# A change to a kernel

A Trainium2 kernel in Tile. Each change is traced through the code before it is run; then its result is given, and at the end why.

## The inputs

From the reference program:

~~~python
D_MODEL = 1024
BATCH = 1
SEQ = 512
DEPTH = 1
N_HEADS_A = 8
HEAD_DIM = 64
WIDTH_A = N_HEADS_A * HEAD_DIM
KV_RANK = 128
IDX_HEADS = 8
IDX_DIM = 64
TOPK_MAX = 256
N_HEADS_B = 8
WIDTH_B = N_HEADS_B * HEAD_DIM
BLOCK_Q = 128
N_BUCKETS = 32
MAX_EXACT = N_BUCKETS // 2
MAX_DISTANCE = 128
ATTN_SCALE = HEAD_DIM ** -0.5
IDX_SCALE = (IDX_HEADS ** -0.5) * (IDX_DIM ** -0.5)
N_GROUPS = 4
EXPERTS_PER_GROUP = 8
N_EXPERTS = N_GROUPS * EXPERTS_PER_GROUP
D_EXPERT = 256
TOP_K_INNER = 2
PLE_DIM = 256
EPS = 1e-6
_COLS = [
    ("q_a", WIDTH_A),
    ("c_kv", KV_RANK),
    ("q_idx", IDX_HEADS * IDX_DIM),
    ("k_idx", IDX_DIM),
    ("w_idx", IDX_HEADS),
    ("qkv_b", 3 * WIDTH_B),
    ("gate_a", D_MODEL),
    ("gate_b", D_MODEL),
]
IN_COLS = sum(c for _, c in _COLS)
kernel_name = "hybrid_dsa_stickbreak_hmoe_block"
_drawn_inputs = setup_inputs
def setup_inputs(seed: int = 0) -> dict:
    key = jax.random.key(seed)
    ks = jax.random.split(key, 24)
    f32 = jnp.float32
    def nrm(k, shape, fan_in):
        return jax.random.normal(k, shape, f32) * (fan_in ** -0.5)
    def gain(k, shape):
        return 1.0 + 0.05 * jax.random.normal(k, shape, f32)
    return {
        "x": jax.random.normal(ks[0], (BATCH, SEQ, D_MODEL), f32),
        "p": jax.random.normal(ks[1], (DEPTH, BATCH, SEQ, PLE_DIM), f32),
        "attn_norm": gain(ks[2], (DEPTH, D_MODEL)),
        "w_in": nrm(ks[3], (DEPTH, D_MODEL, IN_COLS), D_MODEL),
        "kv_norm": gain(ks[4], (DEPTH, KV_RANK)),
        "w_uk": nrm(ks[5], (DEPTH, N_HEADS_A, KV_RANK, HEAD_DIM), KV_RANK),
        "w_uv": nrm(ks[6], (DEPTH, N_HEADS_A, KV_RANK, HEAD_DIM), KV_RANK),
        "rel_bias": 0.5 * jax.random.normal(ks[7], (N_BUCKETS, N_HEADS_A), f32),
        "w_branch_a": nrm(ks[8], (DEPTH, WIDTH_A, D_MODEL), WIDTH_A),
        "w_branch_b": nrm(ks[9], (DEPTH, WIDTH_B, D_MODEL), WIDTH_B),
        "w_out": nrm(ks[10], (DEPTH, D_MODEL, D_MODEL), D_MODEL),
        "ffn_norm": gain(ks[11], (DEPTH, D_MODEL)),
        "w_r1": nrm(ks[12], (DEPTH, D_MODEL, N_GROUPS), D_MODEL),
        "b_r1": 0.01 * jax.random.normal(ks[13], (DEPTH, N_GROUPS), f32),
        "w_r2": nrm(ks[14], (DEPTH, N_GROUPS, D_MODEL, EXPERTS_PER_GROUP), D_MODEL),
        "b_r2": 0.01 * jax.random.normal(ks[15], (DEPTH, N_GROUPS, EXPERTS_PER_GROUP), f32),
        "w_gate": nrm(ks[16], (DEPTH, N_EXPERTS, D_MODEL, D_EXPERT), D_MODEL),
        "w_up": nrm(ks[17], (DEPTH, N_EXPERTS, D_MODEL, D_EXPERT), D_MODEL),
        "w_down": nrm(ks[18], (DEPTH, N_EXPERTS, D_EXPERT, D_MODEL), D_EXPERT),
        "ple_norm": gain(ks[19], (DEPTH, D_MODEL)),
        "w_ple_gate": nrm(ks[20], (DEPTH, D_MODEL, D_MODEL), D_MODEL),
        "w_ple": nrm(ks[21], (DEPTH, PLE_DIM, D_MODEL), PLE_DIM),
        "final_norm": gain(ks[22], (D_MODEL,)),
    }
def setup_inputs(seed=0):
    import zlib
    import numpy as np
    out = dict(_drawn_inputs(seed))
    spreads = {}
    factors = {'kv_norm': 3.131, 'b_r1': 8.0, 'b_r2': 6.96, 'ple_norm': 18.36}
    for name, (base, spread) in spreads.items():
        noise = np.random.default_rng([zlib.crc32(name.encode()), seed]).standard_normal(out[name].shape)
        drawn = base * np.exp(spread * noise) if base else spread * noise
        out[name] = jnp.asarray(drawn.astype(out[name].dtype))
    for name, factor in factors.items():
        out[name] = (out[name] * factor).astype(out[name].dtype)
    return out
~~~

## The kernel

This version passes the check below. Parts that the changes do not touch are left out, as marked.

~~~python
import math
from contextlib import ExitStack
import numpy as np
import concourse.bass as bass
import concourse.tile as tile
from concourse import mybir
from concourse._compat import with_exitstack
F32 = mybir.dt.float32
F32R = mybir.dt.float32r
I32 = mybir.dt.int32
AF = mybir.ActivationFunctionType
ALU = mybir.AluOpType
AX = mybir.AxisListType
PSUM = bass.MemoryType.PSUM
DRAM = bass.MemoryType.DRAM
PAR = dict(DEPTH=3, WPG=13, LP=8, PT=11, LA=1, T5S=0, T5L=2, ENG=('PE',), TMP=18, TMH=6, WRAW=3, RND=[3, 3, 3, 3, 4], TURN=2, ZF=[3, 6, 10, 14, 18, 22, 25, 29], SD=3, UA=17, NORM='dve', EV='mix', SL2='dve')
P = 128
S = 512
D = 1024
NT = S // P
KD = D // P
H = 8
# ... lines 23 to 28 stand in the diff
C_QA, C_CKV, C_QI, C_KI, C_WI = 0, 512, 640, 1152, 1216
C_QB, C_KB, C_VB, C_GA = 1224, 1736, 2248, 2760
def host_consts():
    c = np.zeros((P, 1280), np.float32)
    i = np.arange(P)
    c[:, 0:128] = np.eye(P)
    c[:, 128:256] = -(i[:, None] >= i[None, :]).astype(np.float32)
    c[:, 256:384] = (i[:, None] < i[None, :]).astype(np.float32)
    c[:, 384:896] = np.arange(512)[None, :]
    d = np.maximum(255 - np.arange(384), 0)
    big = 16 + np.floor(np.log(np.maximum(d, 1) / 16.0) / math.log(8.0) * 16 + 1e-9).astype(np.int64)
    bucket = np.where(d < 16, d, np.minimum(big, 31))
    c[:32, 896:1280] = (np.arange(32)[:, None] == bucket[None, :])
    return c
@with_exitstack
def hybrid_layer_kernel(ctx: ExitStack, tc: tile.TileContext, x, p, attn_norm, w_in, kv_norm, w_uk, w_uv,
                        rel_bias, w_branch_a, w_branch_b, w_out, ffn_norm, w_r1, b_r1, w_r2, b_r2,
                        w_gate, w_up, w_down, ple_norm, w_ple_gate, w_ple, final_norm, cst, out, dbg=None):
    nc = tc.nc
    dbg = dbg or {}
# ... lines 49 to 55 stand in the diff
        turn[key] += 1
        return bank(first + turn[key] % n, name)
    def pj(name):
        return rotate("pj", 0, 2, name)
    def at(name):
        return rotate("at", 2, 5, name)
    def aa(name):
        return rotate("aa", 5, 2, name)
    def ov(name):
        return bank(7, name)
    def mm3(o, lhs, rhs, first=True, last=True):
        nc.tensor.matmul(o, lhs[0], rhs[0], start=first, stop=False)
        nc.tensor.matmul(o, lhs[0], rhs[1], start=False, stop=False)
        nc.tensor.matmul(o, lhs[1], rhs[0], start=False, stop=last)
    V = nc.vector
    def pin(made):
        traced = list(nc.cur_bb.bb.instructions)
        at_ = next(i for i in reversed(range(len(traced))) if traced[i] is made.ins)
        prev = next((i for i in reversed(traced[:at_]) if i.engine == made.ins.engine
                     and not isinstance(i, mybir.InstRegisterMove)), None)
        if prev is not None:
            tc.add_manual_dep(made.ins, prev.name,
                              mybir.DependencyInfo(mybir.DependencyClass.NoSync, mybir.DependencyReason.DATA))
        return made
    nc.scalar.preload_act_table_set("natural_log_exp_and_others")
    xin = tc.alloc_tile_pool(name="xin", bufs=4, side="right")
    xs = []
    for t in range(NT):
        xt = xin.tile([P, D], F32, name="xt")
        nc.sync.dma_start(xt, x[0, t * P:(t + 1) * P, :])
        xs.append(xt)
    cst_sb = cp.tile([P, 640], F32, name="cst_sb")
    nc.scalar.dma_start(cst_sb[:, 0:128], cst[:, 0:128])
    norms = cp.tile([32, P], F32, name="norms")
# ... lines 90 to 96 left out
    iota_f = cst_sb[:, 128:256]
    relb = cp.tile([32, H], F32, name="relb")
    negones = cp.tile([P, P], F32R, name="negones")
    V.memset(negones.bitcast(F32), -1.0)
    mhalf = cp.tile([P, 1], F32, name="mhalf")
    V.memset(mhalf, -0.5)
    gains = cp.tile([P, 32], F32, name="gains")
    negtri, strict_r, ones_r = [cp.tile([P, P], F32R, name=n) for n in ("negtri", "strict_r", "ones_r")]
    V.memset(ones_r.bitcast(F32), 1.0)
    def rstd_of(ss, dst, n, hold=lambda made: made):
        hold(V.tensor_scalar(dst, ss, 1.0 / n, EPS, op0=ALU.mult, op1=ALU.add))
        hold(nc.gpsimd.tensor_tensor(dst, dst, mhalf.to_broadcast([P, dst.shape[1]]), op=ALU.pow))
    def split(hi, lo, raw, on="act", gain=None, hold=lambda made: made):
        if on == "pool":
            hold(nc.gpsimd.tensor_scalar(hi, raw, 1.0 if gain is None else gain, 1.0, op0=ALU.mult, op1=ALU.mult))
# ... lines 112 to 115 left out
        else:
            hold(V.scalar_tensor_tensor(lo, raw, gain, hi.bitcast(F32), op0=ALU.mult, op1=ALU.subtract))
    res = tc.alloc_tile_pool(name="res", bufs=1, reuse_waits="tile")
    prj = tc.alloc_tile_pool(name="prj", bufs=1, reuse_waits="tile")
    wpool = tc.alloc_tile_pool(name="wpool", bufs=1, reuse_waits="tile")
# ... lines 121 to 130 left out
    for f in FILLS:
# ... lines 132 to 134 left out
        elif kind == "uv":
            plan[f] = [(j * S, (j + 1) * S, dict(k=H), src[0].rearrange("h c d -> c h d"))
                       for j, src in enumerate((w_uk, w_uv))]
# ... lines 138 to 140 left out
    for c in range(4):
        for b, src in ((1, w_branch_b), (0, w_branch_a)):
            plan["br", b, c] = [(0, 1024, dict(k=4), src[0, :, c * 256:(c + 1) * 256].rearrange("(k p) c -> p k c", p=P))]
    for nh in range(2):
# ... lines 145 to 151 left out
    def w_load():
# ... lines 153 to 155 left out
        for lo_, hi_, kw, src in plan[key]:
            nc.sync.dma_start(raw[:, lo_:hi_].rearrange("p (k c) -> p k c", **kw), src)
        w_raw[key] = raw
    def w_split():
# ... lines 160 to 171 left out
        split(hi[:, :n], lo[:, :n], raw[:, :n], on="pool", **(dict(hold=pin) if w_pos[1] <= 2 else {}))
# ... lines 173 to 182 left out
    gp_ = bank(1, "gains_ps")
    nc.tensor.transpose(gp_[:, :32], norms, ident[:32, :32])
    ss = cp.tile([P, 4], F32, name="ss1")
    for t in range(NT):
        xt = xs[t]
        junk = xin.tile([P, D], F32, tag="junk", name="junk", bufs=1)
        nc.scalar.activation(junk, xt, AF.Square, accum_out=ss[:, t:t + 1])
        rstd_of(ss[:, t:t + 1], ss[:, t:t + 1], D, pin)
        pin(V.tensor_scalar(xt, xt, ss[:, t:t + 1], None, op0=ALU.mult))
    pin(V.tensor_copy(gains, gp_[:, :32]))
# ... lines 193 to 196 left out
    kp = pj("kidx_ps")
    tps = [bank(b, "xT_ps") for b in (2, 3, 4, 5, 6, 7, 0)]
# ... lines 199 to 204 left out
    def split_x(k):
        turn_x(NT - 1, k)
        split(hT[0][:, k, :], hT[1][:, k, :], tps[k], gain=gains[:, k:k + 1], hold=pin)
    def key_index(k):
        mm3(kp[:72], [w[:, k, :] for w in wki], [a[:, k, :] for a in hT], first=k == 0, last=k == KD - 1)
# ... lines 210 to 215 left out
    tps.append(bank(2, "xT_ps"))
# ... lines 217 to 221 left out
    xin.release()
    def proj_fm(key, dst, t0=0):
        w = take(key)
        for k in range(KD):
            mm3(dst[:, t0:], (w[0][:, k, :], w[1][:, k, :]), (hT[0][:, k, t0:], hT[1][:, k, t0:]),
                first=k == 0, last=k == KD - 1)
    att = tc.alloc_tile_pool(name="att", bufs=1)
# ... lines 229 to 235 left out
    def stack_q(src, r0, t0=0):
        q = att.tile([P, S], F32R, tag="qs", bufs=4, name="qs")
        o0 = 64 - r0
        nc.scalar.activation(q[r0:r0 + 64, t0:], src[r0:r0 + 64, t0:], AF.Copy)
        V.tensor_sub(q[o0:o0 + 64, t0:], src[r0:r0 + 64, t0:], q[r0:r0 + 64, t0:].bitcast(F32))
        return q
    def stack_k(src, r0):
        k = att.tile([P, 2, S], F32R, tag="ks", bufs=3, name="ks")
        o0 = 64 - r0
        nc.scalar.activation(k[r0:r0 + 64, 0], src[r0:r0 + 64], AF.Copy)
        nc.scalar.activation(k[o0:o0 + 64, 0], src[r0:r0 + 64], AF.Copy)
        V.tensor_sub(k[r0:r0 + 64, 1], src[r0:r0 + 64], k[r0:r0 + 64, 0].bitcast(F32))
        V.tensor_sub(k[o0:o0 + 64, 1], src[r0:r0 + 64], k[r0:r0 + 64, 0].bitcast(F32))
# ... lines 249 to 254 left out
    nc.scalar.activation(strict_r, tri[:, 128:256], AF.Copy)
# ... lines 256 to 260 left out
    def idx_proj(c):
        qp = pj("qidx_ps")
        proj_fm(("qi", c), qp, P)
        return [stack_q(qp, 64 * hh, P) for hh in range(2)]
    def idx_score(c, qs):
        for hh in range(2):
            h = 2 * c + hh
            for qb in range(1, 4):
                n = (qb + 1) * P
                sp = at("idx_ps")
# ... lines 271 to 274 left out
                if h == 0:
                    V.tensor_scalar(work[qb], r[:, :n], widx[:, qb, h:h + 1], None, op0=ALU.mult)
                else:
                    V.scalar_tensor_tensor(work[qb], r[:, :n], widx[:, qb, h:h + 1], work[qb],
                                           op0=ALU.mult, op1=ALU.add)
    late = {}
    def f_t5():
        rv = pj("rv_ps")
# ... lines 283 to 285 left out
        rv_d = late["rv_d"] = dr.tile([H, P * 384], F32, name="rv_d")
        nc.sync.dma_start(rv_d.rearrange("h (r m) -> h r m", m=384),
                          rvs[:H, None, :384].to_broadcast([H, P, 384]))
    def f_t5_load():
        rv_d = late["rv_d"]
        t5 = late["t5"] = att.tile([P, H, 256], F32, name="t5")
        nc.sync.dma_start(t5, bass.AP(tensor=rv_d.tensor, offset=rv_d.offset + 127,
                                      ap=[[383, P], [P * 384, H], [1, 256]]))
    def index_weights():
        wp = pj("widx_ps")
        for t in range(NT):
            nc.tensor.transpose(wp[:, t * H:(t + 1) * H], widxT[64:72, t * P:(t + 1) * P], ident[64:72, 64:72])
        V.tensor_scalar(widx.rearrange("p t h -> p (t h)"), wp[:, :NT * H], (H ** -0.5) * (HD ** -0.5), None, op0=ALU.mult)
# ... lines 299 to 306 left out
    nc.gpsimd.affine_select(work[0], work[0], pattern=[[-1, P]], compare_op=ALU.is_ge, fill=NEG, base=0,
                            channel_multiplier=1)
    def topk_rounds():
        for qb in range(1, 4):
            w = work[qb]
            d = w[:, qb * P:(qb + 1) * P]
            pin(nc.gpsimd.affine_select(
                d, d, pattern=[[-1, P]], compare_op=ALU.is_ge, fill=MASKED, base=0, channel_multiplier=1))
            for i in range(N_SEL // 8):
                top8 = att.tile([P, 8], F32, tag="top8", name="top8", bufs=2)
                pin(V.max(top8, w))
                V.match_replace(w, top8, w, TAKEN)
                if i == N_SEL // 8 - 1:
                    V.tensor_scalar(w, w, -3.3e38, NEG, op0=ALU.is_gt, op1=ALU.mult)
# ... lines 321 to 326 left out
    def fill(f):
        kind, i = f
        if kind in ("kb", "qb", "qa"):
            tag, sc = ("kpl", 1.0) if kind == "kb" else ("qpl", HD ** -0.5)
            pp = pj(kind + "_ps")
# ... lines 332 to 335 left out
        elif kind == "v":
            c, kh = i // 2, i % 2
            if i == 0:
                late["vb"] = att.tile([P, NT, S], F32, tag="v", bufs=2, name="vb")
            if kh == 0:
                late["vp"] = [pj("v_ps") for _ in range(2)]
            vp, vb = late["vp"], late["vb"]
            w = take(f, 4)
            for t in range(NT):
                o = vp[t // 2][:, (t % 2) * 256:(t % 2 + 1) * 256]
                for k in range(4):
                    hk = [a[:, 4 * kh + k, t * P:(t + 1) * P] for a in hT]
                    s_, l_ = kh == 0 and k == 0 and t % 2 == 0, kh == 1 and k == 3 and t % 2 == 1
                    nc.tensor.matmul(o, hk[0], w[0][:, k, :], start=s_, stop=False, skip_group_check=True)
                    nc.tensor.matmul(o, hk[0], w[1][:, k, :], start=False, stop=False, skip_group_check=True)
                    nc.tensor.matmul(o, hk[1], w[0][:, k, :], start=False, stop=l_, skip_group_check=True)
# ... lines 352 to 354 left out
        elif kind == "ckv":
            cps = pj("ckv_ps")
            proj_fm(f, cps)
            sq = late["sq"] = tmp("sq")
            nc.scalar.activation(sq, cps, AF.Square)
            cT = late["cT"] = tmp("cT")
            V.tensor_scalar(cT, cps, gains[:, 16:17], None, op0=ALU.mult)
        elif kind == "uv":
            uhi, ulo = take(f, 2)
            uk = late["uk"] = att.tile([P, 2, S], F32R, name="uk")
            V.tensor_copy(uk[:, 0], uhi[:, 0])
            V.tensor_copy(uk[:, 1], ulo[:, 0])
            va = late["va"] = att.tile([P, NT, S], F32, tag="v", bufs=2, name="va")
            for t in range(NT):
                vp = pj("va_ps")
                mm3(vp, [c[:, t * P:(t + 1) * P] for c in late["cs"]], (uhi[:, 1], ulo[:, 1]))
                nc.scalar.activation(va[:, t, :], vp, AF.Copy)
        else:
            gp = pj("gate_ps")
# ... lines 374 to 377 left out
    def ckv_norm():
        sps = pj("css_ps")
        for t in range(NT):
            nc.tensor.matmul(sps[:, t:t + 1], late["sq"][:, t * P:(t + 1) * P], ones_r.bitcast(F32)[:, 0:1], start=True, stop=True)
        rc = late["rc"] = att.tile([P, NT], F32, name="rc")
        rstd_of(sps[:, :NT], rc, P)
    def ckv_scale():
        rbp = pj("rb_ps")
        for t in range(NT):
            nc.tensor.transpose(rbp[:, t * P:(t + 1) * P], late["rc"][:, t:t + 1].to_broadcast([P, P]), ident)
        cT = late["cT"]
        V.tensor_mul(cT, cT, rbp)
        late["cs"] = [tmp("cs", F32R) for _ in range(2)]
        split(late["cs"][0], late["cs"][1], cT)
# ... lines 392 to 397 left out
    def strict_causal(t, b):
# ... lines 399 to 403 left out
        nc.gpsimd.affine_select(ap, ap, pattern=pat, compare_op=ALU.is_gt, fill=0.0, base=0, channel_multiplier=-1)
    def b_stack(h):
        hb[h] = {"qk": (stack_q(heads["qb", h // 2], 64 * (h % 2)), stack_k(heads["kb", h // 2], 64 * (h % 2)))}
    def b_z(h):
        q, k = hb[h]["qk"]
        zb, ts, sp = {}, {}, {}
        for b, js in ORDER:
            z = zb[b] = bank(2 + b, "z_ps")
            for j in js:
                n = (4 - j) * P
                o = z[:, BANK[j][1]:BANK[j][1] + n]
                nc.tensor.matmul(o, k[:, 0, j * P:(j + 1) * P], q[:, j * P:], start=j != 3, stop=False,
                                 skip_group_check=True)
                nc.tensor.matmul(o, k[:, 1, j * P:(j + 1) * P], q[:, j * P:], start=False, stop=True,
                                 skip_group_check=True)
# ... lines 419 to 421 left out
        for b, _ in ORDER:
            nc.scalar.activation(ts[b], ts[b], AF.Exp, scale=-1.0)
        for b, _ in ORDER:
            nc.scalar.activation(ts[b], ts[b], AF.Ln, bias=1.0)
            V.scalar_tensor_tensor(ts[b], zb[b][:, :WID[b]], 0.0, ts[b], op0=ALU.max, op1=ALU.add)
            strict_causal(ts[b], b)
        for b, _ in ORDER:
            m = WID[b]
            sp[b] = (tmpw(m, "sh", F32R), tmpw(m, "sl", F32R))
            if b == 2 and PAR['SL2'] == 'pool':
                nc.scalar.activation(sp[b][0], ts[b], AF.Copy)
                nc.gpsimd.tensor_tensor(sp[b][1], ts[b], sp[b][0].bitcast(F32), op=ALU.subtract)
# ... lines 434 to 436 left out
    def b_suffix(h):
        zb, sp = hb[h]["z"], hb[h]["sp"]
        av = hb[h]["av"] = {}
        for b, js in ((1, (3, 1)), (2, (2,)), (0, (0,))):
            z = zb[b]
            for j in js:
                c0, n = BANK[j][1], (4 - j) * P
                for i in range(j, 4):
                    si, ci = sp[BANK[i][0]], BANK[i][1]
                    m = (4 - i) * P
                    for part in range(2):
                        nc.tensor.matmul(z[:, c0 + (i - j) * P:c0 + n], negtri if i == j else negones,
                                         si[part][:, ci:ci + m], start=False, stop=(i == 3 and part == 1),
                                         skip_group_check=True)
            a = tmpw(WID[b], "ba")
            nc.scalar.activation(a, z[:, :WID[b]], AF.Exp)
            strict_causal(a, b)
            av[b] = a
    def b_out(pr):
        o_ps = pj("ob_ps")
        for j in range(4):
            b, c0 = BANK[j]
            for hh in range(2):
                h = 2 * pr + hh
                nc.tensor.matmul(o_ps[64 * hh:64 * hh + 64, j * P:], late["vb"][:, j, h * HD:(h + 1) * HD],
# ... lines 462 to 465 left out
    def a_stack(pr):
        ka = pj("ka_ps")
        uk = late["uk"]
        mm3(ka, [uk[:, i, pr * P:(pr + 1) * P] for i in range(2)], late["cs"])
        sa[pr] = ([stack_q(heads["qa", pr], 64 * hh) for hh in range(2)], [stack_k(ka, 64 * hh) for hh in range(2)])
    def a_bias(u):
# ... lines 472 to 474 left out
        t5 = late["t5"]
        ua[u] = []
        for h in (2 * pr, 2 * pr + 1):
            bm = tmp("bm")
            nc.gpsimd.tensor_tensor(bm[:, n - near:n], work[qb][:, n - near:n], t5[:, h, 256 - near:], op=ALU.add)
            if n > near:
                nc.gpsimd.tensor_scalar(bm[:, :n - near], work[qb][:, :n - near], t5[:, h, 0:1], 1.0,
                                        op0=ALU.add, op1=ALU.mult)
            ua[u].append(bm)
    def a_logits(u):
# ... lines 485 to 487 left out
        for hh in range(2):
            q, k = sa[pr][0][hh], sa[pr][1][hh]
            lg = aa("lg_ps")
            nc.tensor.matmul(lg[:, :n], q[:, qb * P:n], k[:, 0, :n], start=True, stop=False)
            nc.tensor.matmul(lg[:, :n], q[:, qb * P:n], k[:, 1, :n], start=False, stop=True)
# ... lines 493 to 495 left out
            V.tensor_tensor_reduce(out=pt[:, :n], in0=lg[:, :n], in1=bm[:, :n], scale=1.0, scalar=MASKED,
                                   op0=ALU.add, op1=ALU.max, accum_out=st[:, 0:1])
            V.tensor_scalar(st[:, 1:2], st[:, 0:1], -1.0, None, op0=ALU.mult)
            nc.scalar.activation(pt[:, :n], pt[:, :n], AF.Exp, bias=st[:, 1:2], accum_out=st[:, 2:3])
            V.reciprocal(st[:, 3:4], st[:, 2:3])
            if PAR['NORM'] == 'dve':
                V.tensor_scalar(pt[:, :n], pt[:, :n], st[:, 3:4], None, op0=ALU.mult)
            elif PAR['NORM'] == 'pool':
                nc.gpsimd.tensor_scalar(pt[:, :n], pt[:, :n], st[:, 3:4], 1.0, op0=ALU.mult, op1=ALU.mult)
            else:
                nc.scalar.activation(pt[:, :n], pt[:, :n], AF.Copy, scale=st[:, 3:4])
            pts.append(pt)
        ua[u] = pts
    def a_turn(u):
        n = (u % 4 + 1) * P
        out_ = []
        for hh in range(2):
            tp = aa("pT_ps")
            for c in range(n // P):
                nc.tensor.transpose(tp[:, c * P:(c + 1) * P], ua[u][hh][:, c * P:(c + 1) * P], ident)
            ptT = tmp("ptT")
            if hh and PAR['EV'] == 'mix':
                V.tensor_copy(ptT[:, :n], tp[:, :n])
            else:
                nc.scalar.activation(ptT[:, :n], tp[:, :n], AF.Copy)
            out_.append(ptT)
        ua[u] = out_
    def a_out(u):
        pr, qb = u // 4, u % 4
        n = (qb + 1) * P
        if qb == 0:
            sa[pr, "o"] = ov("oa_ps")
        o_ps = sa[pr, "o"]
        for kb in range(qb + 1):
            for hh in range(2):
                h = 2 * pr + hh
                nc.tensor.matmul(o_ps[64 * hh:64 * hh + 64, qb * P:n], late["va"][:, kb, h * HD:(h + 1) * HD],
# ... lines 533 to 538 left out
    def when(i, fn, *a):
        at_fill.setdefault(i, []).append((fn, a))
# ... lines 541 to 560 left out
    for i in range(max(at_fill) + 1):
# ... lines 562 to 569 left out
        if i == 0:
            idx_score(3, idx_last)
            if "score" in dbg:
                for qb in range(1, 4):
                    nc.sync.dma_start(dbg["score"][qb * P:(qb + 1) * P, :(qb + 1) * P], work[qb])
        run_rounds(48 if i + 2 >= UA[0] else PAR['RND'][i % len(PAR['RND'])])
    att.release()
    br = tc.alloc_tile_pool(name="br", bufs=1, reuse_waits="tile")
    xp = tc.alloc_tile_pool(name="xp", bufs=1, side="right", reuse_waits="tile")
    x2 = xp.tile([P, NT, D], F32, name="x2")
    mwa = tc.alloc_tile_pool(name="mwa", bufs=1, side="right", reuse_waits="tile")
    NA, NC, NB = 4, 2, 3
    G, E = 4, 8
    NE, NPR = G * E, G * E // 2
    slots = {"a": (mwa, NA)}
    wq = {}
    NU = 3 * NPR
# ... lines 587 to 590 left out
        return pool.tile([P, 2, 2048], dt, tag="mw", bufs=n, name=name)
# ... lines 592 to 597 left out
    def queue_load(dma):
# ... lines 599 to 601 left out
        queue.append(dma)
    def load_experts(upto, after=()):
        while loaded[0] < min(upto, NU):
# ... lines 605 to 607 left out
            for j in range(2):
                if u < 2:
                    src = (w_gate, w_up)[j][0, 2 * i:2 * i + 2].rearrange("e (p k) f -> p e (k f)", k=KD)
                    load = nc.sync.dma_start(w_[:, j, :].rearrange("p (e c) -> p e c", e=2), src[:, :, u * D:(u + 1) * D])
# ... lines 612 to 625 left out
    for c in range(4):
        prod = {}
        for b in (1, 0):
            ws = take(("br", b, c), 4)
            for g in range(2):
# ... lines 631 to 633 left out
                yp = pj("y_ps") if b == 0 else at("y_ps")
                for k in range(4):
                    mm3(yp, [w_[:, k, g * P:(g + 1) * P] for w_ in ws], [o[:, k, :] for o in os_[b]],
                        first=k == 0, last=k == 3)
# ... lines 638 to 646 left out
    gpm = cp.tile([P, KD], F32, name="gpm")
# ... lines 648 to 650 left out
    for g in range(G):
        nc.scalar.dma_start(wr[:, :, 4 + 8 * g:12 + 8 * g], w_r2[0, g].rearrange("(k p) e -> p k e", p=P))
    V.tensor_tensor(wr, wr, gains[:, 24:32, None].to_broadcast([P, KD, 36]), op=ALU.mult)
    rb = cp.tile([P, 36], F32, name="rb")
    nc.scalar.dma_start(rb[:, 0:4], b_r1.to_broadcast([P, 4]))
    nc.scalar.dma_start(rb[:, 4:36], b_r2[0].rearrange("g e -> (g e)")[None, :].to_broadcast([P, 32]))
    h2_d = dr.tile([S, D], F32, name="h2_d")
    ssh = cp.tile([P, 2, NT], F32, name="ssh")
    h2t = {}
    def add_x2(acc, t, nh):
        xd = x2[:, t, nh * S:(nh + 1) * S]
        V.tensor_add(xd, acc, xd)
        nc.scalar.activation(acc, xd, AF.Square, accum_out=ssh[:, nh, t:t + 1])
    def norm_h2(t):
        s2 = ssh[:, 1, t:t + 1]
        V.tensor_add(s2, ssh[:, 0, t:t + 1], s2)
        rstd_of(s2, s2, D)
        h2 = xp.tile([P, D], F32, tag="xg", bufs=2, name="h2")
        V.tensor_scalar(h2, x2[:, t, :], s2, None, op0=ALU.mult)
# ... lines 670 to 676 stand in the diff
        nc.scalar.activation(flat[:, :256], tp[:, :256], AF.Copy)
        V.tensor_copy(flat[:, 256:], tp[:, 256:])
        h2t[t, nh] = x2T
    def logits(t, nh):
        for k in range(4):
# ... lines 682 to 690 stand in the diff
        load_experts(kk + 1)
        for k2 in range(2):
            k = 2 * kk + k2
            for t in range(NT):
                mm3(accs[t], [m_[:, k, t * P:(t + 1) * P] for m_ in (mh, ml)], [w_[:, k2] for w_ in w],
                    first=k == 0, last=k == KD - 1)
    for t in range(NT):
        add_x2(accs[t], t, 0)
# ... lines 699 to 727 stand in the diff
    mwb = tc.alloc_tile_pool(name="mwb", bufs=1, reuse_waits="tile")
    slots["b"] = (mwb, NB)
    load_experts(NA + NC + NB - 1)
    small = [0]
# ... lines 732 to 841 stand in the diff
        st_[i] = {}
        st_[i]["in"] = nc.gpsimd.indirect_dma_start(out=g_, out_offset=None, in_=h2_d,
                                     in_offset=bass.IndirectOffsetOnAxis(ap=trow[:, i:i + 1], axis=0),
                                     bounds_check=S - 1, oob_is_err=False)
        gk = g_.rearrange("s (p k) -> s k p", k=KD)
        xT = []
        for half in range(2):
            xT.append(xp.tile([P, 4, P], F32, tag="xT", bufs=4, name="xT"))
            tp = at("xg_ps")
            for k in range(4):
                nc.tensor.transpose(tp[:, k * P:(k + 1) * P], gk[:, 4 * half + k, :], ident)
            for k in range(4):
                kk = 4 * half + k
                nc.scalar.activation(xT[half][:, k, :], tp[:, k * P:(k + 1) * P], AF.Copy, scale=gpm[:, kk:kk + 1])
        hT_ = mo.tile([P, S], F32R, tag="hotT", bufs=2, name="hotT")
        V.tensor_scalar(hT_, iota_t, tokf[:, i:i + 1], None, op0=ALU.is_equal)
        st_[i].update(xT=xT, hot=hT_, y={})
    def pair_gu(i):
        xT = st_[i]["xT"]
        gu_ps = pj("gu_ps")
# ... lines 862 to 865 left out
        hid = mo.tile([P, 256], F32, tag="hid", bufs=2, name="hid")
# ... lines 867 to 869 left out
    def pair_hid(i):
        hk = st_[i]["hid"].rearrange("s (p k) -> s k p", k=2)
        tp = pj("hid_ps")
        for k in range(2):
            nc.tensor.transpose(tp[:, k * P:(k + 1) * P], hk[:, k, :], ident)
        hidT = mo.tile([P, 2, P], F32, tag="hidT", bufs=2, name="hidT")
        V.tensor_copy(hidT.rearrange("p k t -> p (k t)"), tp[:, :256])
        st_[i]["hidT"] = hidT
    def pair_down(i):
        hidT = st_[i]["hidT"]
        w = tab[:, 1, i:i + 1]
        for nh in range(2):
            yp = at("yp")
# ... lines 883 to 886 left out
            y = [mo.tile([P, S], F32R, tag="y", bufs=4, name="y" + c) for c in "hl"]
            split(y[0], y[1], yp, gain=w)
            st_[i]["y"][nh] = y
    def pair_out(i, nh, ts=range(NT)):
        yh, yl = st_[i]["y"][nh]
        hT_ = st_[i]["hot"]
        for t in ts:
            cp_ = at("cmb_ps")
            nc.tensor.matmul(cp_, hT_[:, t * P:(t + 1) * P], yh, start=True, stop=False)
            nc.tensor.matmul(cp_, hT_[:, t * P:(t + 1) * P], yl, start=False, stop=True)
            xd = x2[:, t, nh * S:(nh + 1) * S]
            V.tensor_add(xd, cp_, xd)
# ... lines 899 to 908 stand in the diff
            wd_ = hr[:, 0, :].rearrange("p (k d) -> p k d", k=2)
            fh = hr[:, 1, D:].rearrange("p (f s) -> p f s", f=2)
            for t in range(NT):
                hr_ = hr[:, 1, :D]
                nc.sync.dma_start(hr_, h2_d[t * P:(t + 1) * P, :])
                hrk = hr_.rearrange("s (p k) -> s k p", k=KD)
                for k in range(KD):
                    tp = at("of_ps")
                    nc.tensor.transpose(tp[:, :P], hrk[:, k, :], ident)
                    V.tensor_scalar(hT2[:, k, t * P:(t + 1) * P], tp[:, :P], gpm[:, k:k + 1], None,
                                    op0=ALU.mult)
            fw2 = slot("a", F32, "fw")
            fw = [fw2[:, b, :].rearrange("p (k f) -> p k f", k=KD) for b in range(2)]
            with tc.For_i(0, NE, 1) as ei:
                for w_, src in zip(fw, (w_gate, w_up)):
                    nc.sync.dma_start(w_, src[0, bass.ds(ei, 1)].rearrange("o (p k) f -> p (o k) f", k=KD))
                nc.sync.dma_start(wd_, w_down[0, bass.ds(ei, 1)].rearrange("o (k p) f -> p (o k) f", p=P))
                for f in range(2):
                    pp = [pj("ofg"), pj("ofu")]
# ... lines 928 to 933 left out
                for t in range(NT):
                    for nh in range(2):
                        yp = ov("ofy")
# ... lines 937 to 940 left out
                        V.scalar_tensor_tensor(xd, yp, comb[:, t, 0:1], xd, op0=ALU.mult, op1=ALU.add)
                V.tensor_copy(rest[:, :, :NE - 1], comb[:, :, 1:])
                V.tensor_copy(comb[:, :, :NE - 1], rest[:, :, :NE - 1])
# ... lines 944 to 951 left out
    def ple_turn():
        for k in range(2):
            tp = at("pT_ps2")
            for t in range(NT):
                nc.tensor.transpose(tp[:, t * P:(t + 1) * P], ple["p"][:, t, k * P:(k + 1) * P], ident)
            nc.scalar.activation(ple["pT"][:, k, :], tp, AF.Copy)
    def ple_part(t):
        if t == 0:
            ple["pe"] = slot("a", F32, "pe").rearrange("p a (b d) -> p (a b) d", b=2)
        for nh in range(2):
            pp = at("pe_ps")
# ... lines 963 to 974 left out
    def split_wpg(nh, j, where):
        unit = slot(where, F32R, "wpg")
        for k in range(4 * j, 4 * j + 4):
            hi, lo = [unit[:, i, (k % 4) * S:(k % 4 + 1) * S] for i in range(2)]
            raw, g = graw[nh][:, k, :], gains[:, 8 + k:9 + k]
            if nh == 0:
                nc.scalar.activation(hi, raw, AF.Copy, scale=g)
                pin(V.scalar_tensor_tensor(lo, raw, g, hi.bitcast(F32), op0=ALU.mult, op1=ALU.subtract))
            else:
                nc.gpsimd.tensor_scalar(raw, raw, g, 1.0, op0=ALU.mult, op1=ALU.mult)
                nc.scalar.activation(hi, raw, AF.Copy)
                nc.gpsimd.tensor_tensor(lo, raw, hi.bitcast(F32), op=ALU.subtract)
            wpg[k, nh] = (hi, lo)
    ss3 = sm(5, NT)
    h3t = {}
    def turn_h3(t):
        xt = x2[:, t, :]
        if "x3" in dbg:
            nc.sync.dma_start(dbg["x3"][t * P:(t + 1) * P], xt)
# ... lines 994 to 996 left out
        for half in range(2):
            tp = at("h3_ps")
            for k in range(4):
                kk = 4 * half + k
                nc.tensor.transpose(tp[:, k * P:(k + 1) * P], xt[:, kk * P:(kk + 1) * P], ident)
            hi, lo = [hs[:, i, 4 * half:4 * half + 4, :].rearrange("p k t -> p (k t)") for i in range(2)]
            nc.scalar.activation(hi, tp, AF.Copy)
            pin(V.tensor_sub(lo, tp, hi.bitcast(F32)))
        s3 = ss3[:, 0, t:t + 1]
        junk = xp.tile([P, D], F32, tag="xg", bufs=2, name="junk3")
        nc.scalar.activation(junk, xt, AF.Square, accum_out=s3)
        rstd_of(s3, s3, D)
    ready = []
    def finish():
# ... lines 1011 to 1013 left out
        for n, c in enumerate(cuts):
            if n == 2:
                pin(V.scalar_tensor_tensor(xt[:, c], xt[:, c], s3, fin[:, c], op0=ALU.mult, op1=ALU.mult))
            elif n:
                pin(V.tensor_scalar(xt[:, c], xt[:, c], s3, None, op0=ALU.mult))
# ... lines 1019 to 1021 left out
    def gate_x3(t, nh):
# ... lines 1023 to 1025 left out
        for n, w in ((0, 256), (256, 256)) if last_ else ((0, S),):
            c = slice(nh * S + n, nh * S + n + w)
            gp = pj("pg_ps")[:, :w]
            for k in range(KD):
                mm3(gp, [h3t[t][:, i, k, :] for i in range(2)], [a[:, n:n + w] for a in wpg[k, nh]], first=k == 0,
# ... lines 1031 to 1033 left out
            pin(V.tensor_mul(y, y, ple["pe"][:, t, c]))
            pin(V.tensor_add(xt[:, c], xt[:, c], y))
            part = ss3[:, 2, t:t + 1] if nh or n else s3
            if n:
                pin(V.tensor_tensor_reduce(out=y, in0=xt[:, c], in1=xt[:, c], scale=1.0, scalar=0.0, op0=ALU.mult,
                                           op1=ALU.add, accum_out=part))
            else:
                nc.scalar.activation(y, xt[:, c], AF.Square, accum_out=part)
                nc.gpsimd.tensor_tensor(xt[:, c], xt[:, c], fin[:, c], op=ALU.mult)
            if ready:
                finish()
            if nh == 0 or last_ and n == 0:
                V.tensor_scalar(s3, s3 if nh == 0 else part, 1.0 / D, EPS if nh == 0 else s3, op0=ALU.mult, op1=ALU.add)
        if nh:
            pin(V.tensor_scalar(s3, part, 1.0 / D, s3, op0=ALU.mult, op1=ALU.add))
            nc.gpsimd.tensor_tensor(s3, s3, mhalf, op=ALU.pow)
            ready.append(t)
    LATE = NPR - 8
    pair_in(0)
    load_experts(NA + NC + NB, [st_[0]["in"]])
    for i in range(NPR):
        if i == LATE:
            only_b.append(1)
# ... lines 1057 to 1063 left out
        if i == NPR - 1:
# ... lines 1065 to 1067 left out
        if i + 1 < NPR:
# ... lines 1069 to 1072 left out
        if i == NPR - 1:
# ... lines 1074 to 1083 left out
    queue_load(nc.sync.dma_start(fin, final_norm[None, :].to_broadcast([P, D])))
    last = NPR - 1
# ... lines 1086 to 1090 left out
    pair_out(last, 1, (2,))
    turn_h3(1)
    pair_out(last, 0, (3,))
    pair_out(last, 1, (3,))
    ple_part(3)
    split_wpg(1, 0, "b")
    split_wpg(1, 1, "a")
    for nh in range(2):
        for t in range(NT):
            gate_x3(t, nh)
            if nh == 0 and t + 2 < NT:
                turn_h3(t + 2)
    finish()
# ... lines 1104 to 1109 stand in the diff
        "ffn_norm", "w_r1", "b_r1", "w_r2", "b_r2", "w_gate", "w_up", "w_down", "ple_norm", "w_ple_gate", "w_ple",
        "final_norm"]
_OUTS = [((1, 512, 1024), "float32")]
def kernel(**inputs):
    import numpy as _np
    import concourse.bacc as _bacc
    import concourse.tile as _tile
    from concourse import mybir as _mybir
    from concourse.bass_utils import run_bass_kernel_spmd as _run
    nc = _bacc.Bacc("TRN2", target_bir_lowering=False, num_devices=1)
    arrays, args = {}, []
    for name in _INS + ["consts"]:
        a = host_consts() if name == "consts" else _np.ascontiguousarray(inputs[name])
        arrays[f"in_{name}_dram"] = a
        args.append(nc.dram_tensor(f"in_{name}_dram", a.shape, _mybir.dt.from_np(a.dtype), kind="ExternalInput").ap())
    for i, (shape, dtype) in enumerate(_OUTS):
        dt = _mybir.dt.from_np(_np.dtype(dtype))
        args.append(nc.dram_tensor(f"out_{i}_dram", shape, dt, kind="ExternalOutput").ap())
# ... lines 1128 to 1132 left out
~~~

## The check

Each version is built for the chip and then run in the instruction-level simulator with its race detector on. The run must end, and the outputs must be finite and agree with the reference within bounds. A version can fail by a data race, a semaphore race, a deadlock, NaN or inf, wrong values, a read of memory that it has not written, or a refusal by the build. The simulator fills memory that was never written with NaN and refuses most reads of bytes that still belong to an earlier tile. Tile gives a tile its slot at its first write; tiles of one tag take their slots in the order in which the code first writes them, while other ready work may be reordered; a deadlock over slots is found when the kernel is built.

## Change 1, to the kernel above

~~~diff
--- before.py
+++ after.py
@@ -23,6 +23,7 @@
 HD = 64
 EPS = 1e-6
 NEG = -1.0e30
+GONE = 1024
 MASKED = -3.0e38
 TAKEN = -3.4e38
 N_SEL = 128
@@ -49,7 +50,7 @@
     cp = ctx.enter_context(tc.tile_pool(name="const", bufs=1))
     ps = ctx.enter_context(tc.tile_pool(name="ps", bufs=1, space=PSUM))
     dr = ctx.enter_context(tc.tile_pool(name="dr", bufs=1, space=DRAM))
-    turn = {"pj": 0, "at": 0, "aa": 0}
+    turn = {"pj": 0, "at": 0, "aa": 0, "x2T": 0}
     def bank(i, name):
         return ps.tile([P, S], F32, tag=f"bank{i}", bufs=1, name=name)
     def rotate(key, first, n, name):
@@ -670,7 +671,7 @@
         nc.sync.dma_start(h2_d[t * P:(t + 1) * P, :], h2)
     def turn_x2(t, nh):
         x2T = xp.tile([P, 4, P], F32, tag="xT", bufs=4, name="x2T")
-        tp = at("x2T_ps")
+        tp = rotate("x2T", 2, 3, "x2T_ps")
         for k in range(4):
             nc.tensor.transpose(tp[:, k * P:(k + 1) * P], x2[:, t, (4 * nh + k) * P:(4 * nh + k + 1) * P], ident)
         flat = x2T.rearrange("p k t -> p (k t)")
@@ -682,9 +683,88 @@
             nc.tensor.matmul(lgp[:, t * 36:(t + 1) * 36], h2t[t, nh][:, k, :], wr[:, 4 * nh + k, :],
                              start=t == 0 and nh == 0 and k == 0, stop=t == NT - 1 and nh == 1 and k == 3,
                              skip_group_check=True)
-        if nh:
-            V.scalar_tensor_tensor(lg[:, t, :], lgp[:, t * 36:(t + 1) * 36], ssh[:, 1, t:t + 1], rb, op0=ALU.mult,
-                                   op1=ALU.add)
+    CAP = 64
+    def route_setup():
+        rt = late["rt"] = tc.alloc_tile_pool(name="rt", bufs=1, side="right")
+        T = {}
+        for n, shape, dt in (("Es", (2, NT, NE), F32), ("hits", (NT, NE), F32R), ("goh", (NT, G), F32),
+                             ("oh12", (NT, 2, E), F32), ("m8", (NT, 8), F32), ("ix", (NT, 4), F32), ("r", (2, NT), F32),
+                             ("pos", (2, NT), F32), ("ov", (2, NT), F32), ("par", (2, NT), F32),
+                             ("iog", (G,), F32), ("ioe", (E,), F32), ("tok", (NT,), F32), ("lg", (NT, 36), F32)):
+            T[n] = rt.tile([P, *shape], dt, name="rt_" + n)
+        for n, w in (("iog", G), ("ioe", E)):
+            V.tensor_scalar(T[n], iota_f[:, :w], float(-w), None, op0=ALU.add)
+        nc.gpsimd.iota(T["tok"], pattern=[[P, NT]], base=-GONE, channel_multiplier=1, allow_small_or_imprecise_dtypes=True)
+        return T
+    def rtmp(n, shape, dt=F32, bufs=2):
+        return late["rt"].tile([P, *shape], dt, tag="rt_" + n, bufs=bufs, name="rt_" + n)
+    def route_pick(t):
+        lg, ix, m8 = T["lg"][:, t, :], T["ix"][:, t, :], T["m8"][:, t, :]
+        V.scalar_tensor_tensor(lg, lgp[:, t * 36:(t + 1) * 36], ssh[:, 1, t:t + 1], rb, op0=ALU.mult, op1=ALU.add)
+        gl, el = lg[:, 0:G], lg[:, G:].rearrange("p (g e) -> p g e", g=G)
+        goh, oh12, Es = T["goh"][:, t, :], T["oh12"][:, t], T["Es"][:, :, t, :]
+        def first(src, best, io, at_, dst):
+            oh = rtmp("oh", (E,))[:, :io.shape[1]]
+            V.scalar_tensor_tensor(oh, src, best, io, op0=ALU.is_equal, op1=ALU.mult)
+            V.tensor_reduce(at_, oh, axis=AX.X, op=ALU.min)
+            V.tensor_scalar(dst, io, at_, None, op0=ALU.is_equal)
+        V.tensor_reduce(ix[:, 0:1], gl, axis=AX.X, op=ALU.max)
+        first(gl, ix[:, 0:1], T["iog"], ix[:, 1:2], goh)
+        es4, es, es2 = rtmp("es4", (G, E)), rtmp("es", (E,)), rtmp("es2", (E,))
+        V.tensor_tensor(es4, el, goh[:, :, None].to_broadcast([P, G, E]), op=ALU.mult)
+        V.tensor_reduce(es, es4.rearrange("p g e -> p e g"), axis=AX.X, op=ALU.add)
+        V.max(m8, es)
+        first(es, m8[:, 0:1], T["ioe"], ix[:, 2:3], oh12[:, 0])
+        V.scalar_tensor_tensor(es2, oh12[:, 0], MASKED, es, op0=ALU.mult, op1=ALU.add)
+        first(es2, m8[:, 1:2], T["ioe"], ix[:, 3:4], oh12[:, 1])
+        V.tensor_tensor(Es.rearrange("p c (g e) -> p c g e", g=G), goh[:, None, :, None].to_broadcast([P, 2, G, E]),
+                        oh12[:, :, None, :].to_broadcast([P, 2, G, E]), op=ALU.mult)
+        V.tensor_add(T["hits"][:, t, :], Es[:, 0], Es[:, 1])
+    def route_rank(t):
+        n = NT - t
+        nc.tensor.matmul(rkp[:, t * NE:(t + 1) * NE], strict_r, T["hits"][:, t, :], start=t == 0, stop=False,
+                         skip_group_check=True)
+        nc.tensor.matmul(rkp[:, (t + 1) * NE:(NT + 1) * NE], ones_r, T["hits"][:, t:t + 1, :].to_broadcast([P, n, NE]),
+                         start=False, stop=t == NT - 1, skip_group_check=True)
+    def route_rows(t):
+        Es, r, pos, ov_, par = T["Es"][:, :, t, :], *[T[n][:, :, t] for n in ("r", "pos", "ov", "par")]
+        pairs = Es.rearrange("p c (a b) -> p c a b", b=2)
+        oh16, vtok = rtmp("oh16", (2, NPR)), rtmp("vtok", (2, NPR), F32R)
+        V.tensor_reduce(oh16, pairs, axis=AX.X, op=ALU.add)
+        V.tensor_reduce(par, pairs[:, :, :, 1], axis=AX.X, op=ALU.add)
+        V.tensor_scalar(vtok, oh16, T["tok"][:, t:t + 1], None, op0=ALU.mult)
+        junk = rtmp("junk", (2, NE))
+        V.tensor_tensor(junk, Es, rkp[:, None, t * NE:(t + 1) * NE].to_broadcast([P, 2, NE]), op=ALU.mult)
+        V.tensor_reduce(r, junk, axis=AX.X, op=ALU.add)
+        V.tensor_scalar(ov_, r, float(CAP), None, op0=ALU.is_ge)
+        V.scalar_tensor_tensor(pos, par, float(CAP), r, op0=ALU.mult, op1=ALU.add)
+        V.scalar_tensor_tensor(pos, ov_, 1000.0, pos, op0=ALU.mult, op1=ALU.add)
+        hot = rtmp("hot", (2, P), F32R)
+        for c in range(2):
+            V.tensor_scalar(hot[:, c, :], iota_f, T["pos"][:, c, t:t + 1], None, op0=ALU.is_equal)
+        return hot, vtok, oh16
+    def route_table(t, made):
+        hot, vtok, oh16 = made
+        for c in range(2):
+            nc.tensor.matmul(tabp[:, :NPR], hot[:, c, :], vtok[:, c, :], start=t == 0 and c == 0,
+                             stop=t == NT - 1 and c == 1)
+        return made
+    def route_weights(t, made):
+        hot, vtok, oh16 = made
+        lg, ix, m8 = T["lg"][:, t, :], T["ix"][:, t, :], T["m8"][:, t, :]
+        ge, cw, vcw = rtmp("ge", (8,)), rtmp("cw", (2,)), rtmp("vcw", (2, NPR))
+        V.tensor_scalar(ge[:, 0:4], lg[:, 0:G], ix[:, 0:1], None, op0=ALU.subtract)
+        V.tensor_sub(ge[:, 4:5], m8[:, 1:2], m8[:, 0:1])
+        nc.scalar.activation(ge[:, 0:5], ge[:, 0:5], AF.Exp)
+        V.tensor_reduce(ge[:, 5:6], ge[:, 0:4], axis=AX.X, op=ALU.add)
+        V.tensor_scalar(ge[:, 6:7], ge[:, 4:5], 1.0, ge[:, 5:6], op0=ALU.add, op1=ALU.mult)
+        V.reciprocal(cw[:, 0:1], ge[:, 6:7])
+        V.tensor_mul(cw[:, 1:2], cw[:, 0:1], ge[:, 4:5])
+        V.tensor_tensor(vcw, oh16, cw[:, :, None].to_broadcast([P, 2, NPR]), op=ALU.mult)
+        V.tensor_tensor(T["ov"][:, :, t], T["ov"][:, :, t], cw, op=ALU.mult)
+        for c in range(2):
+            nc.tensor.matmul(tabw[:, :NPR], hot[:, c, :].bitcast(F32), vcw[:, c, :], start=t == 0 and c == 0,
+                             stop=t == NT - 1 and c == 1)
     accs = [at("x2_ps") for _ in range(NT)]
     for kk in range(4):
         w = take(("wo", 0, kk), 2, 2)
@@ -699,29 +779,48 @@
     w1 = [take(("wo", 1, kk), 2, 3 - kk) for kk in range(4)]
     br.release()
     wpool.release()
+    T = route_setup()
     mwc = tc.alloc_tile_pool(name="mwc", bufs=1, side="right", reuse_waits="tile")
     slots["c"] = (mwc, NC)
     load_experts(NA + NC)
-    lgp = ov("lgp")
-    lg = cp.tile([P, NT, 36], F32, name="lg")
+    lgp, rkp, tabp, tabw = ov("lgp"), bank(5, "rkp"), bank(6, "tabp"), bank(4, "tabw")
+    rows = {}
     for t in range(NT):
         acc = pj("x2_ps")
         for k in range(KD):
             mm3(acc, [m_[:, k, t * P:(t + 1) * P] for m_ in (mh, ml)], [w_[:, k % 2] for w_ in w1[k // 2]],
                 first=k == 0, last=k == KD - 1)
-            if k == 3:
+            if k == 2:
                 turn_x2(t, 0)
                 if t:
                     turn_x2(t - 1, 1)
+            if k == 2 and t > 1:
+                route_rank(t - 2)
+                rows[t - 2] = route_rows(t - 2)
+            if k == 5:
+                logits(t, 0)
+                if t:
+                    logits(t - 1, 1)
+                    route_pick(t - 1)
+            if k == 6 and t > 1:
+                route_table(t - 2, rows[t - 2])
+                route_weights(t - 2, rows[t - 2])
         add_x2(acc, t, 1)
         norm_h2(t)
-        logits(t, 0)
-        if t:
-            logits(t - 1, 1)
-    turn_x2(NT - 1, 1)
-    logits(NT - 1, 1)
+    t = NT - 1
+    turn_x2(t, 1)
+    route_rank(t - 1)
+    rows[t - 1] = route_rows(t - 1)
+    logits(t, 1)
+    route_pick(t)
+    route_table(t - 1, rows[t - 1])
+    route_rank(t)
+    rows[t] = route_rows(t)
+    route_table(t, rows[t])
     if "x2" in dbg:
         nc.sync.dma_start(dbg["x2"].rearrange("(t p) d -> p t d", p=P), x2)
+    if "lg" in dbg:
+        nc.sync.dma_start(dbg["lg"].rearrange("(t p) c -> p t c", p=P), T["lg"])
     prj.release()
     res.release()
     mo = tc.alloc_tile_pool(name="mo", bufs=1, reuse_waits="tile")
@@ -732,110 +831,22 @@
     def sm(*shape):
         small[0] += 1
         return mo.tile([P, *shape], F32, name=f"sm{small[0]}")
-    if "lg" in dbg:
-        nc.sync.dma_start(dbg["lg"].rearrange("(t p) c -> p t c", p=P), lg)
-    gl = lg[:, :, 0:G]
-    el = lg[:, :, G:].rearrange("p t (g e) -> p t g e", g=G)
-    iom = {n: cp.tile([P, n], F32, name=f"iom{n}") for n in (G, E)}
-    for n in (G, E):
-        pin(V.tensor_scalar(iom[n], iota_f[:, :n], float(-n), None, op0=ALU.add))
-    tok = cp.tile([P, 2, NT], F32, name="tok")
-    nc.gpsimd.iota(tok, pattern=[[0, 2], [P, NT]], base=1, channel_multiplier=1, allow_small_or_imprecise_dtypes=True)
-    def bc(a, n):
-        return a[:, :, None].to_broadcast([P, a.shape[1], n])
-    def first_max(src, n, oh):
-        mx, ix = sm(NT), sm(NT)
-        V.tensor_reduce(mx, src, axis=AX.X, op=ALU.max)
-        V.tensor_tensor(oh, src, bc(mx, n), op=ALU.is_equal)
-        io = iom[n][:, None, :].to_broadcast([P, NT, n])
-        V.tensor_tensor(oh, oh, io, op=ALU.mult)
-        V.tensor_reduce(ix, oh, axis=AX.X, op=ALU.min)
-        V.tensor_tensor(oh, io, bc(ix, n), op=ALU.is_equal)
-        return mx
-    goh, oh12 = sm(NT, G), sm(2, NT, E)
-    gmx = first_max(gl, G, goh)
-    gohb = goh[:, :, :, None].to_broadcast([P, NT, G, E])
-    es4, es = sm(NT, G, E), sm(NT, E)
-    V.tensor_tensor(es4, el, gohb, op=ALU.mult)
-    V.tensor_reduce(es, es4.rearrange("p t g e -> p t e g"), axis=AX.X, op=ALU.add)
-    m1 = first_max(es, E, oh12[:, 0])
-    es2 = sm(NT, E)
-    V.scalar_tensor_tensor(es2, oh12[:, 0], MASKED, es, op0=ALU.mult, op1=ALU.add)
-    m2 = first_max(es2, E, oh12[:, 1])
-    CAP = 64
-    Es = sm(2, NT, NE)
-    for c in range(2):
-        V.tensor_tensor(Es[:, c].rearrange("p t (g e) -> p t g e", g=G), gohb,
-                        oh12[:, c, :, None, :].to_broadcast([P, NT, G, E]), op=ALU.mult)
-    hits = mo.tile([P, NT, NE], F32R, name="hits")
-    V.tensor_add(hits, Es[:, 0], Es[:, 1])
-    rkp = ov("rkp")
-    nc.tensor.matmul(rkp[:, :NT * NE], strict_r, hits.rearrange("p t e -> p (t e)"), start=True, stop=False,
-                     skip_group_check=True)
-    for u in range(NT):
-        n = NT - u
-        nc.tensor.matmul(rkp[:, (u + 1) * NE:(NT + 1) * NE], ones_r, hits[:, u:u + 1, :].to_broadcast([P, n, NE]),
-                         start=False, stop=u == NT - 1, skip_group_check=True)
-    ev = Es.rearrange("p c t (a b) -> p (c t) a b", b=2)
-    oh16, par = sm(2 * NT, NPR), sm(2 * NT)
-    V.tensor_reduce(oh16, ev, axis=AX.X, op=ALU.add)
-    V.tensor_reduce(par, ev[:, :, :, 1], axis=AX.X, op=ALU.add)
-    t1, r, ov_, pos = sm(2, NT * NE), sm(2 * NT), sm(2 * NT), sm(2 * NT)
-    V.tensor_tensor(t1, Es.rearrange("p c t e -> p c (t e)"), rkp[:, None, :NT * NE].to_broadcast([P, 2, NT * NE]),
-                    op=ALU.mult)
-    V.tensor_reduce(r, t1.rearrange("p c (t e) -> p (c t) e", e=NE), axis=AX.X, op=ALU.add)
-    V.scalar_tensor_tensor(pos, par, float(CAP), r, op0=ALU.mult, op1=ALU.add)
-    V.tensor_scalar(ov_, r, float(CAP), None, op0=ALU.is_ge)
-    V.scalar_tensor_tensor(pos, ov_, 1000.0, pos, op0=ALU.mult, op1=ALU.add)
-    ge, gs_, pg = sm(NT, G), sm(NT), sm(NT)
-    V.tensor_tensor(ge, gl, bc(gmx, G), op=ALU.subtract)
-    nc.scalar.activation(ge, ge, AF.Exp)
-    V.tensor_reduce(gs_, ge, axis=AX.X, op=ALU.add)
-    V.reciprocal(pg, gs_)
-    ex, cw = sm(NT), sm(2, NT)
-    V.tensor_sub(ex, m2, m1)
-    nc.scalar.activation(ex, ex, AF.Exp)
-    V.tensor_scalar(cw[:, 0], ex, 1.0, None, op0=ALU.add)
-    V.reciprocal(cw[:, 0], cw[:, 0])
-    V.tensor_mul(cw[:, 1], ex, cw[:, 0])
-    for c in range(2):
-        V.tensor_mul(cw[:, c], cw[:, c], pg)
-    vtok = mo.tile([P, 2 * NT, NPR], F32R, name="vtok")
-    V.tensor_tensor(vtok, oh16, bc(tok.rearrange("p c t -> p (c t)"), NPR), op=ALU.mult)
-    vcw = sm(2 * NT, NPR)
-    V.tensor_tensor(vcw, oh16, bc(cw.rearrange("p c t -> p (c t)"), NPR), op=ALU.mult)
-    tabp, tabw = ov("tabp"), pj("tabw")
-    hots = []
-    for j in range(2 * NT):
-        if j % 4 == 0:
-            hot4 = mo.tile([P, 4, P], F32R, tag="y", bufs=4, name="hot4")
-        hot = hot4[:, j % 4, :]
-        V.tensor_scalar(hot, iota_f, pos[:, j:j + 1], None, op0=ALU.is_equal)
-        nc.tensor.matmul(tabp[:, :NPR], hot, vtok[:, j, :], start=j == 0, stop=j == 2 * NT - 1)
-        hots.append(hot)
-    for j in range(2 * NT):
-        nc.tensor.matmul(tabw[:, :NPR], hots[j].bitcast(F32), vcw[:, j, :], start=j == 0, stop=j == 2 * NT - 1)
     trow = mo.tile([P, NPR], I32, name="trow")
-    empty = sm(NPR)
-    V.tensor_scalar(empty, tabp[:, :NPR], 0.0, 4096.0, op0=ALU.is_equal, op1=ALU.mult)
-    V.scalar_tensor_tensor(trow, tabp[:, :NPR], -1.0, empty, op0=ALU.add, op1=ALU.add)
+    V.tensor_scalar(trow, tabp[:, :NPR], float(GONE), None, op0=ALU.add)
+    for i in (t - 1, t):
+        route_weights(i, rows[i])
     xg = []
     for i in range(2):
         g_ = xp.tile([P, D], F32, tag="xg", bufs=2, name=f"xg{i}")
         nc.gpsimd.memset(g_, 0.0)
         xg.append(g_)
     tokf, tab = sm(NPR), sm(2, NPR)
-    V.tensor_scalar(tokf, tabp[:, :NPR], -1.0, None, op0=ALU.add)
+    V.tensor_scalar(tokf, tabp[:, :NPR], float(GONE), None, op0=ALU.add)
     V.tensor_copy(tab[:, 1, :], tabw[:, :NPR])
-    if "tab" in dbg:
-        V.tensor_copy(tab[:, 0, :], tabp[:, :NPR])
-        nc.sync.dma_start(dbg["tab"], tab.rearrange("p a b -> p (a b)"))
     cntf = sm(1)
     V.tensor_reduce(cntf, rkp[:, 128:128 + NE], axis=AX.X, op=ALU.max)
     cnti = mo.tile([P, 1], I32, name="cnti")
     V.tensor_copy(cnti, cntf)
-    over = sm(2, NT)
-    V.tensor_mul(over.rearrange("p c t -> p (c t)"), ov_, cw.rearrange("p c t -> p (c t)"))
     st_ = {}
     def pair_in(i):
         g_ = xg[i % 2]
@@ -899,10 +910,9 @@
     def overflow():
         most = nc.values_load(cnti[0:1, 0:1], min_val=0, max_val=2 * S)
         with tc.If(most > CAP):
-            comb = sm(NT, NE)
-            V.tensor_tensor(comb, Es[:, 0], bc(over[:, 0], NE), op=ALU.mult)
-            rest = t1[:, 0].rearrange("p (t e) -> p t e", e=NE)
-            V.tensor_tensor(rest, Es[:, 1], bc(over[:, 1], NE), op=ALU.mult)
+            comb, rest = sm(NT, NE), sm(NT, NE)
+            for c, to in enumerate((comb, rest)):
+                V.tensor_tensor(to, T["Es"][:, c], T["ov"][:, c, :, None].to_broadcast([P, NT, NE]), op=ALU.mult)
             V.tensor_add(comb, comb, rest)
             hT2 = slot("a", F32, "hT2").rearrange("p a (k t) -> p (a k) t", t=S)
             hr = slot("a", F32, "hr")
@@ -1104,6 +1114,7 @@
     mwb.release()
     mo.release()
     mwc.release()
+    late["rt"].release()
     mwa.release()
     xp.release()
 _INS = ["x", "p", "attn_norm", "w_in", "kv_norm", "w_uk", "w_uv", "rel_bias", "w_branch_a", "w_branch_b", "w_out",
~~~

### Trace

1. The hunks in order.
   - `GONE = 1024` is added.
   - `turn` gains the key `"x2T"`.
   - `turn_x2` takes its PSUM tile from `rotate("x2T", 2, 3, ...)`, that is banks 2 to 4, instead of `at` (banks 2 to 6).
   - `logits` loses its vector tail. New functions `route_setup`, `rtmp`, `route_pick`, `route_rank`, `route_rows`, `route_table` and `route_weights` use pool `rt` (right side, bufs 1, temporaries bufs 2).
   - The loop over `t` now interleaves routing. `lgp, rkp, tabp, tabw` take banks 7, 5, 6 and 4.
   - The batched routing after the loop is removed. `trow` and `tokf` are formed with `GONE`.
   - `overflow` reads `T["Es"]` and `T["ov"]`. `late["rt"].release()` is added.

2. Pool order. The right side is stacked as `xp`, `mwa`, `rt`, `mwc`. The releases are `mwc`, `rt`, `mwa`, `xp`. This is last in, first out. The `rt` tiles come to roughly 8 to 9 KiB per partition, while the removed `sm` and `hits` tiles free space in `mo`; the full total cannot be formed from the printed lines.

3. Operands of `route_pick`. `lg` is written by `V.scalar_tensor_tensor(lg, lgp[...], ssh[:, 1, t:t + 1], rb, ...)`, with one PSUM tensor input. At iteration t it runs for t-1, and `norm_h2(t-1)` already wrote `ssh[:, 1, t-1]`. Are the logits of t-1 complete by then? `logits(0,0)` is at t=0, k=5; `logits(0,1)` is at t=1, k=5, just before `route_pick(0)`. Yes.

4. Accumulation in `lgp`. The starting matmul is (0,0,k=0) and the stopping one is (3,1,k=3), which are still the first and last issued. Other columns find their bits clear and overwrite. The vector read halfway is a synchronised read, which the Trainium skill's PSUM page says hardware allows in the middle of a group, and the matmuls into `lgp` set `skip_group_check=True`.

5. Accumulation in `rkp`. t=0 writes columns 0:32 with start, then 32:160 with the bits clear, so it overwrites. t=1 adds strict counts to 32:64 and ones to 64:160 (n=3). t=3 adds to 96:128 and 128:160. Tile t's row is complete after `route_rank(t)`, and the total sits in 128:160, where `cntf` reads it. The order of calls is rank(0) at t=2, rank(1) at t=3, then 2 and 3 after the loop; each follows its pick: `route_pick(2)` runs at t=3, k=5, before `route_rank(2)`.

6. Table values. `tok` starts at -1024, so an occupied entry sums to token - 1024 and adding `GONE` gives the token. An empty entry gives 1024, beyond `bounds_check=S - 1` and outside 0..511 for the one-hot. The sentinel holds, token 0 included, since it is stored as -1024.

7. Temporaries with two slots. `hot`, `vtok` and `oh16` of rows 0 are last read by `route_table(0)` and `route_weights(0)` at t=2, k=6. Rows 1 are made at t=3, k=2 and consumed at t=3, k=6. Rows 2 and 3 are alive together at the end: exactly two slots. `first` uses `oh` once per call, within two slots. No cycle arises in `rt`.

8. PSUM rotation. `bank` gives one tile of tag `bank{i}` with bufs=1, and `rotate` first does `turn[key] += 1`, then picks `first + turn[key] % n`. With first 2 and n 3, the calls of `turn_x2` go:
   - call 1, (0,0): 2 + 1 = bank 3
   - call 2, (1,0): bank 4
   - call 3, (0,1): bank 2
   - call 4, (2,0): bank 3
   - call 5, (1,1): bank 4
   - call 6, (3,0): bank 2
   - call 7, (2,1): bank 3
   - call 8, (3,1): 2 + 8 % 3 = bank 4

   Does any call meet a long-lived tile? `tabw` is `bank(4, "tabw")`, so bank 4 needs tracing. Banks 5, 6 and 7 are untouched by the rotation.

9. When does `tabw` hold bank 4? Its first write is in `route_weights(0)`, called under `if k == 6 and t > 1` at t=2. Calls 2 and 5 come before that in code order (t=1 k=2 and t=2 k=2), and their tiles end with the two copies into `flat`. So `tabw` obtains the slot after call 5. At t=3, calls 6 and 7 use banks 2 and 3, and `route_weights(1)` adds to `tabw`. Up to here there is no conflict.

10. After the loop, `turn_x2(t, 1)` with t=3 is call 8. Its first transpose writes a new tile of tag `bank4`, whose only slot belongs to `tabw`. What frees `tabw`? Its remaining accessors are the matmuls of `for i in (t - 1, t): route_weights(i, rows[i])` and the read `V.tensor_copy(tab[:, 1, :], tabw[:, :NPR])`. A slot is released only after all accessors of its tile.

11. Can those accessors run without call 8? `route_weights(3)` reads `hot` and `oh16` from `rows[3]`, plus `T["lg"][:, 3]`. `rows[3]` needs `route_rank(3)` and `T["Es"]` for 3, hence `route_pick(3)`, which reads `lgp` after `logits(3, 1)`. That multiplies `h2t[3, 1]`, the `x2T` tile copied from the very `tp` of call 8. The ring is: call 8 waits for the release of `tabw`; the release waits for `route_weights(3)`; that waits for `logits(3, 1)`; that waits for call 8.

12. Could reordering break the ring? If call 8 took bank 4 before `tabw`'s first write, there would be no ring, but tiles of one tag are first written in code order, and `route_weights(0)` stands before call 8. The edges in step 11 from `route_weights(3)` to `logits(3, 1)` and from there to call 8 are true data dependencies. No other free bank can be chosen, because the tag is fixed by the count of calls. The key `"x2T"` has only this one printed caller, and the batched code it replaces took `tabw` from `pj` only after all turns.

13. Remaining places. `tabp` in bank 6 and `rkp` in bank 5 are next contended by `at` calls in the pair phase, after `trow`, `tokf` and `cntf` have read them in code. `accs` tiles end at `add_x2(accs[t], t, 0)`, before the loop. `T["ov"]` is scaled by `cw` in `route_weights`, called for all four t before `overflow` needs it. Nothing else fails on the printed lines.

14. Weighing. The one fault is the slot cycle on bank 4 between `tabw` and the eighth turn tile; it is independent of timing and of data, and would be met while slots are assigned, before any value is computed. The forecast is a deadlock found by the build.

Verdict before the run: it deadlocks (chance of passing: 3 in 100).

### Result

The version deadlocked.

~~~text
DeadlockException: Deadlock detected!
Tile x2T_ps_4298 (needed by I-4299, InstMatmult from kernel.py::676) is waiting for a slot of tag 'bank4' of pool 'ps' (bufs=1); all of that tag's slots are held by tabw_3947.
Tile ew_4453 (needed by I-4454, InstDMACopy from kernel.py::612) is waiting for a slot of tag 'mw' of pool 'mwa' (bufs=4); all of that tag's slots are held by ew_3773, ew_3806, ew_3838, ew_3870.
If the tiles on a line above must be live at the same time, raise bufs= for their tag or give some of them another tag.
  line 1139, in kernel: with _tile.TileContext(nc) as tc:
~~~

## Trying a fix

Steps 8 to 11 found this ring: x2T_ps_4298 is call 8, its I-4299 the transpose at line 676, and tabw_3947 holds bank4. The mw line likely follows from stalled experts. Turns must keep off long-lived banks, so they rotate over 2 and 3 only.

~~~diff
--- before.py
+++ after.py
@@ -672,5 +672,5 @@
     def turn_x2(t, nh):
         x2T = xp.tile([P, 4, P], F32, tag="xT", bufs=4, name="x2T")
-        tp = rotate("x2T", 2, 3, "x2T_ps")
+        tp = rotate("x2T", 2, 2, "x2T_ps")
         for k in range(4):
             nc.tensor.transpose(tp[:, k * P:(k + 1) * P], x2[:, t, (4 * nh + k) * P:(4 * nh + k + 1) * P], ident)
~~~

Call 8 now picks 2 + 8 % 2 = bank 2, whose previous tile, call 6, ends with its two copies. Banks 4 to 7 stay with tabw, rkp, tabp and lgp until their reads. No storage is added. The remaining risks are a value or space fault in the new routing that the deadlock hid, or a real ring over mw slots behind left-out lines; the printed code shows neither. Chance of passing: 87 in 100.

The patched version passed the check.

The pass confirms the ring through bank 4 and shows that the waiting `mw` tile was no separate fault. The patched version was not run on a chip. The patch cures the fault and keeps the interleaved routing; it gives up one of the three banks over which turns could overlap. The cause says "Turns must keep off long-lived banks", but calls 2 and 5 used bank 4 harmlessly, before the first write of `tabw`. Tying the `mw` wait to the experts' work rested on left-out lines.

## Why change 1 failed

A tile's slot is freed only after its last accessor, and tiles of one tag are first written in code order. So a tile that is first written after the slot's holder in code order, and that feeds a later access of that holder, can never take that one slot. The first half comes from `bufs=1` in `bank` and the release rule, the second from the stated slot order. Before the change, `tabw` came from `pj` after all turns, so no turn waited for it.

On a chip. The build stops while the instructions are being ordered, so no program exists and nothing reaches a chip.

The trace in hindsight. Steps 8 to 11 decided it: the count of calls, then the path from the last turn tile to the accumulator's remaining writes.

Step 2 is false: "roughly 8 to 9 KiB per partition". The fixed `rt` tiles take 2,816 bytes and the doubled temporaries 2 × 1,928 = 3,856, in all 6,672 bytes before padding, about 6.5 KiB.

The trace did not foresee the second wait, on tag `mw`. The pass of the patched version settles that the pools fit, which step 2 left open because of omitted lines, and that the two-slot temporaries of step 7 make no cycle.

To carry over. When a long-lived PSUM accumulator is pinned to a bank that a rotation also visits, count the rotation's calls up to the accumulator's last reader, and check whether any call on that bank after the accumulator's first write feeds one of the accumulator's own remaining accesses.
